# A change to a kernel

A Trainium2 kernel in raw Bass. Each change is traced through the code before it is run; then its result is given, and at the end why.

## The inputs

From the reference program:

~~~python
D_MODEL = 1024
BATCH = 1
SEQ = 512
DEPTH = 2
HEAD_DIM = 64
NSA_HEADS = 8
NSA_KV_GROUPS = 2
NSA_HPG = NSA_HEADS // NSA_KV_GROUPS
CMP_LEN = 32
CMP_STRIDE = 16
CMP_HIDDEN = 256
SEL_BLOCK = 64
SEL_TOPK = 16
WINDOW = 512
NSA_QBLOCK = 64
FORCE_BONUS = 1e4
GLA_HEADS = 4
GLA_DK = 32
GLA_DV = 64
GLA_RANK = 16
GLA_TAU = 16.0
GLA_CHUNK = 64
SG_GROUPS = 4
SG_CH = 64
SG_CHUNK = 128
NSA_W = NSA_HEADS * HEAD_DIM
GLA_W = GLA_HEADS * GLA_DV
SG_W = SG_GROUPS * SG_CH
D_MIX = NSA_W + GLA_W + SG_W
KV_W = NSA_KV_GROUPS * HEAD_DIM
IN_SIZES = (NSA_W, KV_W, KV_W, KV_W, KV_W, KV_W, KV_W, NSA_HEADS * 3,
            GLA_HEADS * GLA_DK, GLA_HEADS * GLA_DK, GLA_W, GLA_RANK, GLA_W, 2 * SG_W)
D_IN = sum(IN_SIZES)
D_FF = -(-8 * D_MODEL // (3 * 256)) * 256
ROPE_THETA = 10000.0
NORM_EPS = 1e-6
DEPTH_2 = 1
GRID_W = 64
CTX_LEN = 256
Q_BLOCK = 128
DIFF_HEADS = 4
DIFF_V_DIM = 2 * HEAD_DIM
DIFF_WIDTH = DIFF_HEADS * DIFF_V_DIM
GQA_Q_HEADS = 8
GQA_KV_HEADS = 2
def setup_inputs(seed=0):
    out = dict(first_inputs(seed))
    for name, value in second_inputs(seed + 1).items():
        if name != "x":
            out[name + "_2"] = value
    return out
def setup_inputs(seed=0):
    import zlib
    import numpy as np
    out = dict(_drawn_inputs(seed))
    spreads = {}
    factors = {'attn_norm': 4.719,
     'cmp_pos_k': 8.0,
     'cmp_pos_v': 3.573,
     'gla_b_up': 5.949,
     'gla_norm': 8.0,
     'sg_ln_g': 8.0,
     'sg_ln_b': 8.0,
     'ffn_norm': 4.953,
     'final_norm': 2.759,
     'b_mod_2': 6.382,
     'norm1_g_2': 8.0,
     'norm2_g_2': 8.0,
     'diff_lq1_2': 8.0,
     'diff_lk1_2': 8.0,
     'diff_lq2_2': 5.757,
     'diff_lk2_2': 3.771,
     'diff_subln_g_2': 8.0,
     'gqa_q_norm_g_2': 8.0,
     'gqa_k_norm_g_2': 8.0,
     'peer_wq_2': 3.835,
     'peer_subkeys_2': 3.808,
     'peer_u_2': 4.279,
     'peer_v_2': 3.805,
     'final_norm_g_2': 2.838}
    for name, (base, spread) in spreads.items():
        noise = np.random.default_rng([zlib.crc32(name.encode()), seed]).standard_normal(out[name].shape)
        drawn = base * np.exp(spread * noise) if base else spread * noise
        out[name] = __import__('jax').numpy.asarray(drawn.astype(out[name].dtype))
    for name, factor in factors.items():
        out[name] = (out[name] * factor).astype(out[name].dtype)
    return out
~~~

## The kernel

This version passes the check below. Parts that the changes do not touch are left out, as marked.

~~~python
import itertools
from contextlib import ExitStack
import numpy as np
import concourse.bass as bass
from concourse import mybir
F32 = mybir.dt.float32
F32R = mybir.dt.float32r
BF16 = mybir.dt.bfloat16
U32 = mybir.dt.uint32
ALU = mybir.AluOpType
ACT = mybir.ActivationFunctionType
AX_X = mybir.AxisListType.X
P = 128
D = 1024
KT = D // P
S = 512
ST = S // P
CTX = 256
HD = 64
DEPTH = 2
FF = 2816
FT = FF // P
NC_BLK = (S - 32) // 16 + 1
# ... lines 24 to 28 left out
Z_ROWS = 1280
T_VS, T_VW, T_GV, T_V, T_U, T_GR = 0, 128, 256, 512, 768, 1024
T_COLS = 1280
# ... lines 32 to 39 left out
def sbuf(nc, shape, dt):
    return nc.sbuf_tensor(f"sbuf{next(NAMES)}", shape, dt)
def psum(nc, shape, dt):
    return nc.psum_tensor(f"psum{next(NAMES)}", shape, dt)
class Sems:
    def __init__(self, nc, ctx):
        self.nc, self.ctx = nc, ctx
    def one(self, name, credit=0):
        handle = self.ctx.enter_context(self.nc.semaphore(f"{name}_{next(NAMES)}"))
        self.ctx.callback(self.nc.gpsimd.sem_clear, handle)
        if credit:
            self.nc.gpsimd.sem_inc(handle, credit)
        return handle
    def two(self, name, credit=0):
        return [self.one(name + "0", credit), self.one(name + "1", credit)]
# ... lines 55 to 64 left out
def split_products(nc, acc, kt, w_high, w_low, x_high, x_low, ready=None):
    for k in range(kt):
        if ready:
            ready(k)
        nc.tensor.matmul(acc, w_high(k), x_high(k), start=(k == 0), stop=False)
        nc.tensor.matmul(acc, w_high(k), x_low(k), start=False, stop=False)
        mm = nc.tensor.matmul(acc, w_low(k), x_high(k), start=False, stop=(k == kt - 1))
    return mm
# ... lines 73 to 81 left out
def load_all(nc, moves):
    with ExitStack() as ctx:
        landed = Sems(nc, ctx).one("copies_landed")
        block = ctx.enter_context(nc.Block())
        @block.sync
        def _(sp):
            for dst, src in moves:
                sp.dma_start(dst, src).then_inc(landed, 16)
            sp.wait_ge(landed, 16 * len(moves))
def rmsnorm(nc, C, src, gain, dst, n=S, shift=None, gain_src=None, high=None, low=None, then_load=None,
            src_landed=None, weights=None):
    with ExitStack() as ctx:
        sem = Sems(nc, ctx)
# ... lines 95 to 97 left out
        total = ctx.enter_context(psum(nc, [P, S], F32))
        squared, summed, rooted, inverted, scaled, done, highs, gain_landed = [
            sem.one(x) for x in ("squared", "summed", "rooted", "inverted", "scaled", "norm_done", "highs_made", "gain_landed")]
        block = ctx.enter_context(nc.Block())
        @block.sync
        def _(sp):
            if gain_src is not None:
                sp.dma_start(gain, gain_src).then_inc(gain_landed, 16)
            if then_load is not None:
                then_load(sp)
# ... lines 108 to 123 left out
        def _(pe):
            for k in range(KT):
                pe.wait_ge(squared, k + 1)
                mm = nc.tensor.matmul(total[:, :n], C.ones[:, :], squares[:, k, :n], start=(k == 0), stop=(k == KT - 1))
            mm.then_inc(summed, 1)
# ... lines 129 to 152 left out
def turn_and_project(nc, C, weight, src, x, gate=None):
    with ExitStack() as ctx:
        sem = Sems(nc, ctx)
        w = ctx.enter_context(sbuf(nc, [P, 2, D], F32))
        w_high, w_low = [ctx.enter_context(sbuf(nc, [P, 2, D], F32R)) for _ in range(2)]
        x_high, x_low = [ctx.enter_context(sbuf(nc, [P, KT, S], F32R)) for _ in range(2)]
        ps = ctx.enter_context(psum(nc, [P, 4, S], F32))
        acc = ctx.enter_context(psum(nc, [P, 2, S], F32))
        w_landed = sem.two("w_landed")
        turned, highs, lows, high_done, low_done, mm_done, added = [sem.one(x) for x in (
            "turned", "highs_made", "lows_made", "high_done", "low_done", "mm_done", "added")]
        block = ctx.enter_context(nc.Block())
        @block.sync
        def _(sp):
            for m in range(KT):
                if m >= 2:
                    sp.wait_ge(low_done, m - 1)
                sp.dma_start(w[:, m % 2, :], weight[m]).then_inc(w_landed[m % 2], 16)
# ... lines 171 to 220 left out
    blocks = 6 * D // S // DEPTH
# ... lines 222 to 225 left out
        sem = Sems(nc, ctx)
        w_high, w_low = [ctx.enter_context(sbuf(nc, [P, 2, FT * P], F32R)) for _ in range(2)]
        sums = ctx.enter_context(sbuf(nc, [P, 2, 2, S], F32))
        acc = ctx.enter_context(psum(nc, [P, 2, S], F32))
        total = ctx.enter_context(psum(nc, [P, S], F32))
        high_done, low_done, mm_done, added = [sem.one(x) for x in ("high_done", "low_done", "mm_done", "added")]
        part = lambda h: slice(h * FT * P // 2, (h + 1) * FT * P // 2)
        mod_landed, mixed, summed = sem.two("mod_landed"), sem.one("mixed"), sem.one("mod_summed")
        block = ctx.enter_context(nc.Block())
# ... lines 235 to 274 left out
        def _(act):
            for m in range(KT):
                act.wait_ge(w_landed, 16 * (m + 1))
                if m >= 2:
                    act.wait_ge(mm_done, m - 1)
                for h in range(2):
                    nc.scalar.activation(w_high[:, m % 2, part(h)], w[:, part(h)], ACT.Copy).then_inc(high_done, 1)
# ... lines 282 to 315 left out
    def __init__(self, nc, ctx, weight):
        assert FT % 2 == 0
        self.nc, self.weight = nc, weight
        sem = Sems(nc, ctx)
        self.w = ctx.enter_context(sbuf(nc, [P, 2, KT * P], F32))
        self.w_high, self.w_low = [ctx.enter_context(sbuf(nc, [P, 2, KT * P], F32R)) for _ in range(2)]
        self.w_landed, self.high_done = sem.two("w_landed"), sem.two("high_done")
        self.low_done, self.mm_done = sem.two("low_done", 1), sem.two("mm_done", 1)
    def load(self, sp):
        for j in range(2):
            sp.dma_start(self.w[:, j, :], self.weight[j, 0]).then_inc(self.w_landed[j], 16)
# ... lines 327 to 341 left out
        nc, w, w_high, w_low = self.nc, self.w, self.w_high, self.w_low
        w_landed, low_done, mm_done = self.w_landed, self.low_done, self.mm_done
# ... lines 344 to 358 left out
            def _(sp):
                def body(p, s):
                    for j in range(2):
                        sp.wait_ge(low_done[j], 2 * p + s + 2)
                        sp.dma_start(w[:, j, :], self.weight[j, 2 * p + s + 1]).then_inc(w_landed[j], 16)
                paired(sp, FT - 1, body)
                load_next(sp)
            @block.tensor
            def _(pe):
                def body(p, s):
                    pe.wait_ge(product[s], p + 1)
                    for j in range(2):
                        pe.wait_ge(low_done[j], 2 * p + s + 2)
                        split_products(nc, acc[:, 2 * s + j, :], KT, lambda k: w_high[:, j, k * P:(k + 1) * P],
                                       lambda k: w_low[:, j, k * P:(k + 1) * P], lambda k: h_high[:, k, :],
                                       lambda k: h_low[:, k, :]).then_inc(mm_done[j], 1)
                paired(pe, FT, body)
            @block.scalar
            def _(act):
                def gate(p, s, split_next):
                    split_next(0)
                    act.wait_ge(product[s], p + 1)
                    act.wait_ge(mm_done[0], 2 * p + s + 2)
                    nc.scalar.activation(sig[:, s, :], acc[:, 2 * s, :], ACT.Silu).then_inc(gated[s], 1)
                    split_next(1)
                ahead(act, self.high, gate)
# ... lines 385 to 400 left out
class Item:
    def __init__(self, q, k, v, kind, keys, first_q=False, first_k=False, first_v=False):
# ... lines 403 to 414 left out
    def blocks(self, t):
# ... lines 416 to 418 left out
class Rows:
    def __init__(self, tiles, high, low, n):
        self.tiles, self.high, self.low, self.n = tiles, high, low, n
        self.results, self.used = len(tiles), len(tiles) * KT * P
    def loads(self, w):
        return [(w[:, m * KT * P:(m + 1) * KT * P], tile[0]) for m, tile in enumerate(self.tiles)]
    def finish(self, m):
        return self.tiles[m][1]
class Cols:
    def __init__(self, weight, width, dst, high, low, n):
        self.weight, self.width, self.dst, self.high, self.low, self.n = weight, width, dst, high, low, n
        self.each = min(S // width, n // P)
        self.results, self.used = n // P // self.each, KT * width
# ... lines 432 to 435 left out
class Projection:
    Z = 4
    def __init__(self, nc, ctx, C, units, tables=(None, None, None), tables_landed=None, tables_need=0):
        self.nc, self.C, self.units = nc, C, units
        self.cos, self.sin, self.rot = tables
        self.tables_landed, self.tables_need = tables_landed, tables_need
        self.w = ctx.enter_context(sbuf(nc, [P, 2, max(x.used for x in units)], F32))
        self.w_landed = Sems(nc, ctx).two("w_landed")
        self.need, loaded = [], [0, 0]
        for u, unit in enumerate(units):
            loaded[u % 2] += len(unit.loads(self.w[:, u % 2, :]))
            self.need.append(16 * loaded[u % 2])
# ... lines 448 to 454 stand in the diff
        R = len(results)
        res0 = running([unit.results for unit in units])
        how = [units[u].finish(m) for u, m in results]
        norms, ropes = running(["norm" in x for x in how]), running(["rope" in x for x in how])
        first = lambda r: results[r][1] == 0
        with ExitStack() as ctx:
            sem = Sems(nc, ctx)
            sb = lambda shape, dt=F32: ctx.enter_context(sbuf(nc, shape, dt))
            w_high, w_low = [sb(list(w.shape), F32R) for _ in range(2)]
# ... lines 464 to 466 left out
            acc = ctx.enter_context(psum(nc, [P, 4, S], F32))
            total = ctx.enter_context(psum(nc, [P, 2, S], F32))
            turned = ctx.enter_context(psum(nc, [P, 2, S], F32))
            (high_done, low_done, mm_done, evacuated, squared, summed, rooted, inverted, normed, turn_done, cos_done, sin_done,
             roped) = [sem.one(x) for x in ("high_done", "low_done", "mm_done", "evacuated", "squared", "summed", "rooted",
                                            "inverted", "normed", "turn_done", "cos_done", "sin_done", "roped")]
            stored = [sem.one(f"stored{i}") for i in range(Z)]
            block = ctx.enter_context(nc.Block())
            def place(r):
# ... lines 476 to 479 left out
                rows = slice(m * unit.each * P, (m + 1) * unit.each * P)
# ... lines 481 to 486 left out
            def _(sp):
                def store(r):
# ... lines 489 to 492 left out
                    else:
                        sp.wait_ge(roped, ropes[r] + 1)
                    buffer, dst = place(r)
                    sp.dma_start(dst, buffer).then_inc(stored[r % Z], 16)
                for r in range(R):
                    u = results[r][0]
# ... lines 499 to 510 stand in the diff
            def _(pe):
                def products(r):
                    u, m = results[r]
                    unit, s = units[u], u % 2
# ... lines 515 to 541 left out
                def turn(r):
# ... lines 543 to 550 left out
                        pe.wait_ge(sin_done, i - 1)
                    nc.tensor.matmul(turned[:, i % 2, 0:n], self.rot[:, :], z[:, r % Z, 0:n],
                                     start=True, stop=True).then_inc(turn_done, 1)
# ... lines 554 to 559 stand in the diff
                        turn(r - 2)
            @block.scalar
            def _(act):
                def split(u):
                    used = units[u].used
                    act.wait_ge(self.w_landed[u % 2], self.need[u])
                    if u >= 2:
                        act.wait_ge(mm_done, res0[u - 1])
                    nc.scalar.activation(w_high[:, u % 2, 0:used], w[:, u % 2, 0:used], ACT.Copy).then_inc(high_done, 1)
                def evacuate(r):
                    n, i = width(r), norms[r]
                    act.wait_ge(mm_done, r + 1)
                    if "norm" in how[r]:
                        if i >= 2:
                            act.wait_ge(summed, i - 1)
                        nc.scalar.activation(sq[:, i % 2, 0:n], acc[:, r % 4, 0:n], ACT.Square).then_inc(squared, 1)
                    if r >= Z:
                        act.wait_ge(stored[r % Z], 16 * (r // Z))
                    nc.scalar.activation(z[:, r % Z, 0:n], acc[:, r % 4, 0:n], ACT.Copy).then_inc(evacuated, 1)
                def take_root(r):
# ... lines 580 to 583 left out
                    nc.scalar.activation(root[:, i % 2, 0:n], total[:, i % 2, 0:n], ACT.Sqrt, bias=C.eps[:, 0:1],
                                         scale=1.0 / HD).then_inc(rooted, 1)
                split(0)
                for r in range(R + 1):
                    if r < R:
# ... lines 589 to 594 stand in the diff
            def _(dve):
                def lower(u):
                    used = units[u].used
                    dve.wait_ge(high_done, u + 1)
                    nc.vector.tensor_tensor(w_low[:, u % 2, 0:used], w[:, u % 2, 0:used], w_high[:, u % 2, 0:used].bitcast(F32),
                                            ALU.subtract).then_inc(low_done, 1)
# ... lines 601 to 611 left out
                def rotate(r):
# ... lines 613 to 620 left out
                    dve.wait_ge(turn_done, i + 1)
                    nc.vector.tensor_tensor(t2[:, i % 2, 0:n], turned[:, i % 2, 0:n], self.sin[:, 0:n],
                                            ALU.mult).then_inc(sin_done, 1)
                    dve.wait_ge(cos_done, i + 1)
                    dve.wait_ge(sin_done, i + 1)
                    nc.vector.tensor_tensor(z[:, r % Z, 0:n], t1[:, i % 2, 0:n], t2[:, i % 2, 0:n], ALU.add).then_inc(roped, 1)
                lower(0)
# ... lines 628 to 633 stand in the diff
                        rotate(r - 2)
def warm_up(nc, C, bank):
    for _ in range(WARM):
        nc.tensor.matmul(bank[:, :], C.ident_r[:, :], C.ident_r[:, :].unsqueeze(1).to_broadcast([P, S // P, P]),
                         start=True, stop=True)
def attention(nc, C, items, q_src, k_src, v_src, n_q, n_k, n_v, keypad, dv, out, gates=None, own_mask=None, lam=None,
# ... lines 640 to 646 left out
    RING, LEAD = 3 if side else 4, 2
# ... lines 648 to 655 left out
    with ExitStack() as ctx:
        sem = Sems(nc, ctx)
        sb = lambda shape, dt=F32: ctx.enter_context(sbuf(nc, shape, dt))
# ... lines 659 to 685 left out
        block = ctx.enter_context(nc.Block())
# ... lines 687 to 691 left out
        def _(sp):
            for i in range(N):
# ... lines 694 to 703 left out
                        sp.wait_ge(q_lowered, n - RING + 1)
                    for half in range(2):
                        sp.dma_start(q_in[half * HD:(half + 1) * HD, r, :], q_src(x.q)).then_inc(q_landed[r], 16)
# ... lines 707 to 712 stand in the diff
        def _(pe):
            def raw(i, n):
                x = items[i]
# ... lines 716 to 1018 left out
        def _(pool):
# ... lines 1020 to 1031 left out
            def add(i, u):
# ... lines 1033 to 1037 left out
                nc.gpsimd.tensor_tensor(place, part[:, n % 2, :, :], place, ALU.add).then_inc(added, 1)
            for i in range(min(LEAD + 1, N)):
                lower(i)
            for i in range(N):
                if i + LEAD + 1 < N:
                    lower(i + LEAD + 1)
                if side:
                    for step in range(block0[i], block0[i + 1]):
                        side.pool(pool, step)
                    if i >= LEAD and adds_to(i - LEAD):
                        add(i - LEAD, 0)
                elif adds_to(i):
                    for u in range(HALVES):
                        add(i, u)
# ... lines 1052 to 1200 stand in the diff
        self.nc, self.C, self.A, self.l = nc, C, A, l
        self.zT, self.ztok, self.rank_d, self.out = zT, ztok, rank_d, out
        sem = Sems(nc, ctx)
        sb = lambda shape: ctx.enter_context(sbuf(nc, shape, F32))
# ... lines 1205 to 1218 left out
        self.bank = ctx.enter_context(psum(nc, [P, S], F32))
# ... lines 1220 to 1228 left out
        self.base = [3] + [8 + 6 * n for n in range(8)] + [55]
# ... lines 1230 to 1241 left out
    def load(self, sp):
        A, l, zT, ztok = self.A, self.l, self.zT, self.ztok
        tokens = lambda at, n: ztok[:, at:at + n].rearrange("(t p) c -> p t c", p=P)
        for dst, src in ((self.rank[:, :], self.rank_d), (self.wup[:, :], A["gla_up"][l]), (self.bup[:, :], A["gla_b"][l]),
                         (self.q[:, :], zT[Z_GQ:Z_GQ + P, :]), (self.k[:, :], zT[Z_GK:Z_GK + P, :])):
            sp.dma_start(dst, src).then_inc(self.up_landed, 16)
        for dst, src in ((self.vu, tokens(T_V, 512)), (self.w, A["sg_w"][l]), (self.sbias[:, :], A["sg_b"][l]),
                         (self.lng, A["sg_lng"][l].to_broadcast([P, 256])), (self.lnb, A["sg_lnb"][l].to_broadcast([P, 256])),
                         (self.causal[:, :], A["c_causal"])):
            sp.dma_start(dst, src).then_inc(self.sg_landed, 16)
        for dst, src in ((self.v[:, :, :], tokens(T_GV, 256)), (self.r[:, :, :], tokens(T_GR, 256)),
                         (self.mask[:, :, :], A["c_levels"]), (self.norm[:, :], A["gla_g"][l].to_broadcast([P, HD]))):
# ... lines 1254 to 1257 left out
        nc, H, DK, bank = self.nc, self.H, self.DK, self.bank
# ... lines 1259 to 1296 left out
        nc, C = self.nc, self.C
# ... lines 1298 to 1330 left out
        nc, bank, S_OUT = self.nc, self.bank, slice(768, 1024)
# ... lines 1332 to 1478 left out
        sem = Sems(nc, ctx)
        sb = lambda shape: ctx.enter_context(sbuf(nc, shape, F32))
        b = sb([P, 6 * KT])
        n1s, n2s, l, prod, tot, e = sb([P, KT]), sb([P, KT]), sb([P, 4, HD]), sb([P, 2, HD]), sb([P, 2]), sb([P, 2])
        landed, biased, done, exped = [sem.one(x) for x in ("landed", "biased", "dve_done", "exp_done")]
        block = ctx.enter_context(nc.Block())
        @block.sync
        def _(sp):
            sp.dma_start(b[:, :], bias).then_inc(landed, 16)
            sp.dma_start(n1s[:, :], n1).then_inc(landed, 16)
            sp.dma_start(n2s[:, :], n2).then_inc(landed, 16)
            for i in range(4):
                sp.dma_start(l[:, i, :], lqk[i].to_broadcast([P, HD])).then_inc(landed, 16)
# ... lines 1492 to 1508 left out
        def _(act):
            act.wait_ge(done, 5)
            nc.scalar.activation(e[:, :], tot[:, :], ACT.Exp).then_inc(exped, 1)
def turn(nc, C, count, src, take):
    with ExitStack() as ctx:
        sem = Sems(nc, ctx)
        ps = ctx.enter_context(psum(nc, [P, 4, S], F32))
        turned, taken = sem.one("turned"), sem.one("taken")
        block = ctx.enter_context(nc.Block())
        @block.tensor
        def _(pe):
            for i in range(count):
                if i >= 4:
                    pe.wait_ge(taken, i - 3)
                nc.tensor.transpose(ps[:, i % 4, 0:P], src(i), C.ident[:, :]).then_inc(turned, 1)
        @block.vector
        def _(dve):
            for i in range(count):
                dve.wait_ge(turned, i + 1)
                take(dve, i, ps[:, i % 4, 0:P]).then_inc(taken, 1)
class QueryPicks:
    T, Z, NEAR, KEPT = TOPK, 4, 4, 112
    def __init__(self, nc, ctx, C, A, high, low):
        self.nc, self.C, self.A, self.high, self.low = nc, C, A, high, low
        self.w = ctx.enter_context(sbuf(nc, [P, 2, 2 * KT * P], F32))
        self.w_landed = Sems(nc, ctx).two("w_landed")
    def load(self, sp, h):
        for m in range(2):
            sp.dma_start(self.w[:, h % 2, m * KT * P:(m + 1) * KT * P], self.A["wq"][2 * h + m]
                         ).then_inc(self.w_landed[h % 2], 16)
    def run(self, stream, ids, weights, iota, iota_landed):
        nc, C, A, w, T, Z, KEPT = self.nc, self.C, self.A, self.w, self.T, self.Z, self.KEPT
# ... lines 1541 to 1562 left out
            def _(sp):
                for h in range(PH):
                    if h >= 2:
                        sp.wait_ge(scored, h - 1)
                    for p in range(2):
                        sp.dma_start(kk[:, h % 2, p, :], A["keys"][2 * h + p]).then_inc(keys_landed[h % 2], 16)
                    if h + 2 < PH:
                        sp.wait_ge(low_done, h + 1)
                        self.load(sp, h + 2)
# ... lines 1572 to 1739 left out
RING = 8
# ... lines 1741 to 1743 left out
def peer_experts(nc, C, xT, hT, h_tok, stream, ids, weights, ut, u, v, u_in, y, x_d):
    DENSE = (ST - GT) * P
# ... lines 1746 to 1752 left out
    rows = [(xT, hT)[r // 4][:, r % 4 * 2:r % 4 * 2 + 2, :].rearrange("p k s -> p (k s)") for r in range(RING)]
# ... lines 1754 to 1764 left out
        sem = Sems(nc, ctx)
        sb = lambda shape, dt=F32: ctx.enter_context(sbuf(nc, shape, dt))
        odd = sb([P, D])
        u_high, u_low = sb([P, 2, D], F32R), sb([P, 2, D], F32R)
        h_high, h_low = sb([P, KT, DENSE], F32R), sb([P, KT, DENSE], F32R)
# ... lines 1770 to 1783 left out
        turned, copied, high_made, low_made, one_made, equal_made, parts_made, gates_begun, gates_made, gates_taken, a_made, gelu_done, w_made, y_made = [sem.one(x) for x in (
            "picks_turned", "picks_copied", "high_made", "low_made", "one_made", "equal_made", "parts_made", "gates_begun", "gates_made", "gates_taken", "a_made", "gelu_done", "w_made", "y_made")]
# ... lines 1786 to 1789 left out
        block = ctx.enter_context(nc.Block())
# ... lines 1791 to 2047 left out
    xT=(D, S), gains1=(DEPTH, P, KT), gains2=(DEPTH, P, KT), gain_end=(P, KT),
    w_fm=(DEPTH, Z_ROWS // P, P, D), w_tm=(DEPTH, D, T_COLS), w_small=(DEPTH, P, KT, 40),
    cw1=(DEPTH, 2, P, 16, 256), cw2=(DEPTH, 2, P, 2, HD), cpos=(DEPTH, 2, P, 16),
# ... lines 2051 to 2061 left out
def build(nc, A, out, stop=None):
    with ExitStack() as ctx:
        sb = lambda shape, dt=F32: ctx.enter_context(sbuf(nc, shape, dt))
        dram = lambda name, shape: nc.dram_tensor(name, shape, F32).ap()
# ... lines 2066 to 2071 left out
        with ExitStack() as c2:
            sem = Sems(nc, c2)
            landed, made, cond_landed = sem.one("consts_landed"), sem.one("consts_made"), sem.one("cond_landed")
# ... lines 2075 to 2078 left out
            def _(sp):
                for dst, name in ((C.ident, "c_ident"), (C.ones64, "c_ones64"), (mask_q, "c_mask_q"),
                                  (mask_k, "c_mask_k")):
                    sp.dma_start(dst[:, :], A[name]).then_inc(landed, 16)
                sp.dma_start(cond[:, :, :], A["cvec"]).then_inc(cond_landed, 16)
            @block.scalar
            def _(act):
                act.wait_ge(cond_landed, 16)
                nc.scalar.activation(C.cond[:, :, :], cond[:, :, :], ACT.Silu)
            @block.vector
            def _(dve):
# ... lines 2090 to 2092 left out
                nc.vector.tensor_copy(C.ident_b[:, :], C.ident[:, :]).then_inc(made, 1)
                nc.vector.tensor_copy(C.ident_r[:, :], C.ident[:, :]).then_inc(made, 1)
                nc.vector.tensor_copy(C.mask_q[:, :], mask_q[:, :]).then_inc(made, 1)
                nc.vector.tensor_copy(C.mask_k[:, :], mask_k[:, :]).then_inc(made, 1)
                nc.vector.tensor_scalar(C.neg_ident[:, :], C.ident[:, :], -1.0, None, ALU.mult).then_inc(made, 1)
        xT, hT, mod = sb([P, KT, S]), sb([P, KT, S]), sb([P, 6 * KT, 2])
# ... lines 2099 to 2103 left out
def store_x(nc, xT, hT, out, stop):
    moves = [(out[k * P:(k + 1) * P, :], (xT if stop == "b1" else hT)[:, k, :]) for k in range(KT)]
    load_all(nc, moves)
def block1(nc, A, C, xT, hT, mod, keep):
    dram = lambda name, shape: nc.dram_tensor(name, shape, F32).ap()
    zT, ztok = dram("zT", (Z_ROWS, S)), dram("ztok", (S, T_COLS))
# ... lines 2110 to 2120 stand in the diff
                gain, cos, sin, rot = sb([P, KT]), sb([P, S]), sb([P, S]), sb([P, P])
                h_high, h_low = sb([P, KT, S], F32R), sb([P, KT, S], F32R)
                tables_landed = Sems(nc, c2).one("tables_landed")
                ends = [("rope", roped[at:at + P, :]) for at in (0, 128, 256, 384)]
                ends += [("plain", zT[Z_KC:Z_KC + P, :]), ("plain", zT[Z_VC:Z_VC + P, :])]
# ... lines 2126 to 2152 stand in the diff
            def k_src(k):
                b, g = k // 2, k % 2
                return roped[krow[b] + g * HD:krow[b] + (g + 1) * HD, :] if b else kc_d[g]
# ... lines 2156 to 2159 left out
            attention(nc, C, items, lambda h: roped[h * HD:(h + 1) * HD, :], k_src, v_src, 8, 6, 6, S, HD, heads,
                      gates=gates, own_mask=(cmp_q, cmp_k), side=side)
            c2.close()
            turn_and_project(nc, C, A["w_out"][l], heads, xT)
        with ExitStack() as ctx:
            a_high, a_low = [ctx.enter_context(sbuf(nc, [P, FT, S], F32R)) for _ in range(2)]
            w_down, down_landed = ctx.enter_context(sbuf(nc, [P, FT * P], F32)), Sems(nc, ctx).one("w_down_landed")
            with ExitStack() as c2:
                gain, h_high, h_low = [c2.enter_context(sbuf(nc, *x)) for x in (([P, KT], F32), ([P, KT, S], F32R),
# ... lines 2169 to 2180 left out
def block2(nc, A, C, xT, hT, mod):
    dram = lambda name, shape: nc.dram_tensor(name, shape, F32).ap()
# ... lines 2183 to 2185 left out
    with ExitStack() as ctx:
# ... lines 2187 to 2190 left out
        with ExitStack() as c2:
            sb2 = lambda shape, dt=F32: c2.enter_context(sbuf(nc, shape, dt))
            cos, sin, rot, gqg, gkg = sb2([P, S]), sb2([P, S]), sb2([P, P]), sb2([P, 1]), sb2([P, 1])
            h_high, h_low = sb2([P, KT, S], F32R), sb2([P, KT, S], F32R)
# ... lines 2195 to 2368 left out
~~~

## The check

Each version is built for the chip and then run in the instruction-level simulator with its race detector on. The run must end, and the outputs must be finite and agree with the reference within bounds. A version can fail by a data race, a semaphore race, a deadlock, NaN or inf, wrong values, a read of memory that it has not written, or a refusal by the build. The simulator fills memory that was never written with NaN and refuses most reads of bytes that still belong to an earlier tile. The race detector takes semaphore waits and drains, with what follows from them, as order. Queue order serves between TensorE's matmuls and transposes, except in the row-tile case below; on another engine it does not order a compute instruction's write after an earlier compute instruction's read, whatever the distance. It also counts as data races, when nothing orders them, two engines on one PSUM bank and 32-partition quadrant, reads included; two matmuls from different row tiles of one tiling mode into one bank and quadrant; and two Pool instructions in which different Q7 cores both read or both write the same 16 partitions, the cores being counted from each operand's start partition. A wait on an engine's compute instruction covers its earlier compute instructions. Most reads of SBUF or PSUM bytes last written under another tensor's name are refused, padding included.

## Change 1, to the kernel above

~~~diff
--- before.py
+++ after.py
@@ -448,7 +448,7 @@
     def load(self, sp, u):
         for dst, src in self.units[u].loads(self.w[:, u % 2, :]):
             sp.dma_start(dst, src).then_inc(self.w_landed[u % 2], 16)
-    def run(self, load_next=None):
+    def run(self, front=None):
         nc, C, units, w, Z = self.nc, self.C, self.units, self.w, self.Z
         U = len(units)
         results = [(u, m) for u, unit in enumerate(units) for m in range(unit.results)]
@@ -499,12 +499,14 @@
                     if first(r) and u + 2 < U:
                         sp.wait_ge(low_done, u + 1)
                         self.load(sp, u + 2)
-                    if load_next is not None and r == R // 2:
-                        load_next(sp)
                     if r >= 3:
                         store(r - 3)
+                    if front is not None:
+                        front.sync(sp, r, stored)
                 for r in range(max(0, R - 3), R):
                     store(r)
+                if front is not None:
+                    front.last_sync(sp)
                 for s in range(min(Z, R)):
                     sp.wait_ge(stored[s], 16 * ((R - 1 - s) // Z + 1))
             @block.tensor
@@ -554,6 +556,8 @@
                 for r in range(R + 2):
                     if r < R:
                         products(r)
+                    if front is not None:
+                        front.tensor(pe, r, total, self.rot)
                     if 1 <= r < R + 1 and "norm" in how[r - 1]:
                         head_sums(r - 1)
                     if r >= 2 and "rope" in how[r - 2]:
@@ -589,6 +593,8 @@
                         if first(r) and results[r][0] + 1 < U:
                             split(results[r][0] + 1)
                         evacuate(r)
+                    if front is not None:
+                        front.scalar(act, r, total)
                     if r >= 1 and "norm" in how[r - 1]:
                         take_root(r - 1)
             @block.vector
@@ -628,6 +634,8 @@
                 for r in range(R + 2):
                     if r < R and first(r) and results[r][0] + 1 < U:
                         lower(results[r][0] + 1)
+                    if front is not None:
+                        front.vector(dve, r, total)
                     if 1 <= r < R + 1 and "norm" in how[r - 1]:
                         normalise(r - 1)
                     if r >= 2 and "rope" in how[r - 2]:
@@ -707,6 +715,8 @@
                 if x.first_v:
                     at = v[0:x.keys, x.v, 0, 0:dv] if x.keys < P else v[:, x.v, 0:x.kt, 0:dv]
                     sp.dma_start(at, v_src(x.v)).then_inc(v_landed[x.v], 16)
+                if i == LEAD and side:
+                    side.load(sp)
                 if i == 0 and wide:
                     sp.dma_start(gain[:, :], subln.to_broadcast([P, P])).then_inc(gain_landed, 16)
         @block.tensor
@@ -1052,149 +1062,176 @@
             if side:
                 for i in range(N - LEAD, N):
                     add(i, 0)
-def cast_masks(nc, src_q, src_k, cmp_q, cmp_k):
+def load_and_cast(nc, moves, src_q, src_k, cmp_q, cmp_k):
     with ExitStack() as ctx:
         sem = Sems(nc, ctx)
         q, k = ctx.enter_context(sbuf(nc, [P, ST, 32], F32)), ctx.enter_context(sbuf(nc, [32, S], F32))
-        landed, cast = sem.one("landed"), sem.one("cast")
+        landed, moved, cast = sem.one("landed"), sem.one("moved"), sem.one("cast")
         block = ctx.enter_context(nc.Block())
         @block.sync
         def _(sp):
             sp.dma_start(q[:, :, :], src_q).then_inc(landed, 16)
             sp.dma_start(k[:, :], src_k).then_inc(landed, 16)
+            for dst, src in moves:
+                sp.dma_start(dst, src).then_inc(moved, 16)
+            sp.wait_ge(moved, 16 * len(moves))
         @block.vector
         def _(dve):
             dve.wait_ge(landed, 32)
             nc.vector.tensor_copy(cmp_q[:, :, :], q[:, :, :]).then_inc(cast, 1)
             nc.vector.tensor_copy(cmp_k[:, :], k[:, :]).then_inc(cast, 1)
-def gates_and_rank(nc, C, weight, h, gates, rank_d):
-    with ExitStack() as ctx:
+class FrontWork:
+    def __init__(self, nc, ctx, C, A, l, zT, w1_first, gates, rank_d, kc_d, vc_d, h_high, h_low):
+        self.nc, self.C, self.A, self.l, self.zT, self.gates, self.rank_d = nc, C, A, l, zT, gates, rank_d
+        self.kc_d, self.vc_d, self.h_high, self.h_low = kc_d, vc_d, h_high, h_low
+        nb = NC_BLK
         sem = Sems(nc, ctx)
-        w = ctx.enter_context(sbuf(nc, [P, KT, 40], F32))
-        g, r = [ctx.enter_context(sbuf(nc, [40, S], F32)) for _ in range(2)]
-        acc = ctx.enter_context(psum(nc, [P, S], F32))
-        turned = ctx.enter_context(psum(nc, [P, ST, 24], F32))
-        landed, mm_done, made, turn_done, stored = [
-            sem.one(x) for x in ("w_landed", "mm_done", "made", "turn_done", "stored")]
-        block = ctx.enter_context(nc.Block())
-        @block.sync
-        def _(sp):
-            sp.dma_start(w[:, :, :], weight).then_inc(landed, 16)
-            sp.wait_ge(made, 2)
-            sp.dma_start(rank_d, r[24:40, :]).then_inc(stored, 16)
-            sp.wait_ge(stored, 16)
-        @block.tensor
-        def _(pe):
-            pe.wait_ge(landed, 16)
-            for k in range(KT):
-                mm = nc.tensor.matmul(acc[0:40, :], w[:, k, :], h[:, k, :], start=(k == 0), stop=(k == KT - 1))
-            mm.then_inc(mm_done, 1)
-            pe.wait_ge(made, 1)
-            for t in range(ST):
-                mm = nc.tensor.transpose(turned[:, t, :], g[0:24, t * P:(t + 1) * P], C.ident[0:24, 0:24])
-            mm.then_inc(turn_done, 1)
-        @block.scalar
-        def _(act):
-            act.wait_ge(mm_done, 1)
-            nc.scalar.activation(g[:, :], acc[0:40, :], ACT.Sigmoid).then_inc(made, 1)
-            nc.scalar.activation(r[:, :], acc[0:40, :], ACT.Copy).then_inc(made, 1)
-            act.wait_ge(turn_done, 1)
-            nc.scalar.activation(gates[:, :, :], turned[:, :, :], ACT.Copy)
-def compress(nc, C, A, l, zT, w1s, w1_landed, kc_d, vc_d, load_next):
-    nb = NC_BLK
-    with ExitStack() as ctx:
-        sem = Sems(nc, ctx)
-        sb = lambda shape: ctx.enter_context(sbuf(nc, shape, F32))
-        raw, w2s, poss = sb([P, 4, S]), sb([P, 2, 2, HD]), sb([P, 2, 16])
-        blocks, hidt = sb([P, 2, 16, 2 * nb]), sb([2 * nb, 2, 256])
-        hid = sb([P, 4, 2 * nb])
-        rot, kc_cos, kc_sin = sb([P, P]), sb([HD, 2 * nb]), sb([HD, 2 * nb])
-        kc, kcos, ksin, kout, vc = sb([HD, 2 * nb]), sb([HD, 2 * nb]), sb([HD, 2 * nb]), sb([HD, 2 * nb + 1]), sb([nb, 2, HD])
-        acc = ctx.enter_context(psum(nc, [P, 2, S], F32))
-        acct = ctx.enter_context(psum(nc, [P, S], F32))
-        acck = ctx.enter_context(psum(nc, [P, 2, S], F32))
-        landed, hid_mm, blocks_made, hidt_made, hid_turned, hid_made, kc_mm, kc_copied, turned, vc_mm, dve_done, roped, vc_made, stored = [
-            sem.one(x) for x in ("landed", "hid_mm", "blocks_made", "hidt_made", "hid_turned", "hid_made", "kc_mm", "kc_copied", "turned",
-                                 "vc_mm", "parts_made", "roped", "vc_made", "stored")]
-        block = ctx.enter_context(nc.Block())
-        @block.sync
-        def _(sp):
-            n = 0
+        sb = lambda shape, dt=F32: ctx.enter_context(sbuf(nc, shape, dt))
+        self.w, self.w_high, self.w_low = sb([P, KT, 40]), sb([P, KT, 40], F32R), sb([P, KT, 40], F32R)
+        self.g, self.r = sb([40, S]), sb([40, S])
+        self.w1s = (w1_first, sb([P, 16, 256]))
+        self.raw, self.w2s, self.poss = sb([P, 4, S]), sb([P, 2, 2, HD]), sb([P, 2, 16])
+        self.blocks, self.hidt, self.hid = sb([P, 2, 16, 2 * nb]), sb([2 * nb, 2, 256]), sb([P, 4, 2 * nb])
+        self.kc_cos, self.kc_sin = sb([HD, 2 * nb]), sb([HD, 2 * nb])
+        self.kc, self.kcos, self.ksin = sb([HD, 2 * nb]), sb([HD, 2 * nb]), sb([HD, 2 * nb])
+        self.kout, self.vc = sb([HD, 2 * nb + 1]), sb([nb, 2, HD])
+        (self.small_landed, self.w1_landed, self.raw_landed, self.small_high, self.small_low, self.gates_mm, self.made,
+         self.gates_turned, self.gates_taken, self.hid_mm, self.blocks_made, self.hidt_made, self.hid_turned, self.hid_made,
+         self.kc_mm, self.kc_copied, self.turned, self.vc_mm, self.parts_made, self.roped, self.vc_made, self.stored) = [
+            sem.one(x) for x in (
+                "small_landed", "w1_landed", "raw_landed", "small_high", "small_low", "gates_mm", "made", "gates_turned",
+                "gates_taken", "hid_mm", "blocks_made", "hidt_made", "hid_turned", "hid_made", "kc_mm", "kc_copied", "turned",
+                "vc_mm", "parts_made", "roped", "vc_made", "stored")]
+    def load(self, sp):
+        A, l = self.A, self.l
+        sp.dma_start(self.w[:, :, :], A["w_small"][l]).then_inc(self.small_landed, 16)
+        for j in range(2):
+            sp.dma_start(self.w2s[:, j, :, :], A["cw2"][l][j]).then_inc(self.w1_landed, 16)
+            sp.dma_start(self.poss[:, j, :], A["cpos"][l][j]).then_inc(self.w1_landed, 16)
+            sp.dma_start(self.w1s[j] if j == 0 else self.w1s[1][:, :, :], A["cw1"][l, j]).then_inc(self.w1_landed, 16)
+        for dst, src in ((self.kc_cos, "c_kcos"), (self.kc_sin, "c_ksin")):
+            sp.dma_start(dst[:, :], A[src]).then_inc(self.w1_landed, 16)
+    def sync(self, sp, r, stored):
+        if r == 7:
             for j in range(2):
+                sp.wait_ge(stored[j], 16)
                 base = (Z_KC, Z_VC)[j]
                 for g in range(2):
-                    rows = zT[base + g * HD:base + (g + 1) * HD, :]
-                    sp.dma_start(raw[0:HD, 2 * j + g, :], rows).then_inc(landed, 16)
-                    sp.dma_start(raw[HD:P, 2 * j + g, 0:S - 1], rows[:, 1:S]).then_inc(landed, 16)
-                sp.dma_start(w2s[:, j, :, :], A["cw2"][l][j]).then_inc(landed, 16)
-                sp.dma_start(poss[:, j, :], A["cpos"][l][j]).then_inc(landed, 16)
-            for dst, src in ((rot, "c_rot"), (kc_cos, "c_kcos"), (kc_sin, "c_ksin")):
-                sp.dma_start(dst[:, :], A[src]).then_inc(landed, 16)
-            load_next(sp)
-            sp.wait_ge(roped, 2)
-            for g in range(2):
-                sp.dma_start(kc_d[g], kout[:, g * nb:(g + 1) * nb + 1]).then_inc(stored, 16)
-            sp.wait_ge(vc_made, 1)
-            for g in range(2):
-                sp.dma_start(vc_d[g], vc[:, g, :]).then_inc(stored, 16)
-            sp.wait_ge(stored, 64)
-        @block.tensor
-        def _(pe):
+                    rows = self.zT[base + g * HD:base + (g + 1) * HD, :]
+                    sp.dma_start(self.raw[0:HD, 2 * j + g, :], rows).then_inc(self.raw_landed, 16)
+                    sp.dma_start(self.raw[HD:P, 2 * j + g, 0:S - 1], rows[:, 1:S]).then_inc(self.raw_landed, 16)
+            sp.wait_ge(self.made, 2)
+            sp.dma_start(self.rank_d, self.r[24:40, :]).then_inc(self.stored, 16)
+    def last_sync(self, sp):
+        nb = NC_BLK
+        sp.wait_ge(self.vc_made, 1)
+        for g in range(2):
+            sp.dma_start(self.vc_d[g], self.vc[:, g, :]).then_inc(self.stored, 16)
+        sp.wait_ge(self.roped, 2)
+        for g in range(2):
+            sp.dma_start(self.kc_d[g], self.kout[:, g * nb:(g + 1) * nb + 1]).then_inc(self.stored, 16)
+        sp.wait_ge(self.stored, 80)
+    def tensor(self, pe, r, banks, rot):
+        nc, C, nb = self.nc, self.C, NC_BLK
+        if r == 2:
+            pe.wait_ge(self.small_low, 1)
+            split_products(nc, banks[0:40, 0, :], KT, lambda k: self.w_high[:, k, :], lambda k: self.w_low[:, k, :],
+                           lambda k: self.h_high[:, k, :], lambda k: self.h_low[:, k, :]).then_inc(self.gates_mm, 1)
+        if r == 5:
+            pe.wait_ge(self.made, 2)
+            for t in range(ST):
+                mm = nc.tensor.transpose(banks[:, 1, t * 24:(t + 1) * 24], self.g[0:24, t * P:(t + 1) * P],
+                                         C.ident[0:24, 0:24])
+            mm.then_inc(self.gates_turned, 1)
+        if r in (12, 13):
+            j = r - 12
+            if j == 0:
+                pe.wait_ge(self.w1_landed, 16 * 8)
+            else:
+                pe.wait_ge(self.gates_taken, 1)
+            pe.wait_ge(self.blocks_made, 16 * (j + 1))
+            for ch in range(16):
+                w1 = self.w1s[j][:, ch, :]
+                mm = nc.tensor.matmul(banks[0:2 * nb, j, 0:256], self.blocks[:, j, ch, :], w1,
+                                      start=(ch == 0), stop=(ch == 15))
+            mm.then_inc(self.hid_mm, 1)
+        if r == 15:
+            pe.wait_ge(self.hidt_made, 2)
             for j in range(2):
-                pe.wait_ge(w1_landed[j], 16)
-                pe.wait_ge(blocks_made, 16 * (j + 1))
-                for ch in range(16):
-                    mm = nc.tensor.matmul(acc[0:2 * nb, j, 0:256], blocks[:, j, ch, :], w1s[j][:, ch, :],
-                                          start=(ch == 0), stop=(ch == 15))
-                mm.then_inc(hid_mm, 1)
-            for j in range(2):
-                pe.wait_ge(hidt_made, j + 1)
                 for m in range(2):
                     at = (2 * j + m) * 2 * nb
-                    mm = nc.tensor.transpose(acct[:, at:at + 2 * nb], hidt[:, j, m * P:(m + 1) * P],
+                    mm = nc.tensor.transpose(banks[:, 0, at:at + 2 * nb], self.hidt[:, j, m * P:(m + 1) * P],
                                              C.ident[0:2 * nb, 0:2 * nb])
-            mm.then_inc(hid_turned, 1)
-            pe.wait_ge(hid_made, 1)
+            mm.then_inc(self.hid_turned, 1)
+        if r == 17:
+            pe.wait_ge(self.hid_made, 1)
             for m in range(2):
-                mm = nc.tensor.matmul(acck[0:HD, 0, 0:2 * nb], w2s[:, 0, m, :], hid[:, m, :], start=(m == 0), stop=(m == 1))
-            mm.then_inc(kc_mm, 1)
+                mm = nc.tensor.matmul(banks[0:HD, 1, 0:2 * nb], self.w2s[:, 0, m, :], self.hid[:, m, :],
+                                      start=(m == 0), stop=(m == 1))
+            mm.then_inc(self.kc_mm, 1)
             for g in range(2):
                 for m in range(2):
-                    mm = nc.tensor.matmul(acck[0:nb, 1, g * HD:(g + 1) * HD], hid[:, 2 + m, g * nb:(g + 1) * nb],
-                                          w2s[:, 1, m, :], start=(m == 0), stop=(m == 1))
-            mm.then_inc(vc_mm, 1)
-            pe.wait_ge(kc_copied, 1)
-            nc.tensor.matmul(acck[0:HD, 0, 128:128 + 2 * nb], rot[0:HD, 0:HD], kc[:, :], start=True,
-                             stop=True).then_inc(turned, 1)
-        @block.scalar
-        def _(act):
-            for j in range(2):
-                act.wait_ge(hid_mm, j + 1)
-                nc.scalar.activation(hidt[:, j, :], acc[0:2 * nb, j, 0:256], ACT.Gelu_apprx_tanh).then_inc(hidt_made, 1)
-            act.wait_ge(hid_turned, 1)
-            nc.scalar.activation(hid[:, :, :], acct[:, 0:8 * nb].rearrange("p (i n) -> p i n", i=4),
-                                 ACT.Copy).then_inc(hid_made, 1)
-            act.wait_ge(kc_mm, 1)
-            nc.scalar.activation(kc[:, :], acck[0:HD, 0, 0:2 * nb], ACT.Copy).then_inc(kc_copied, 1)
-            act.wait_ge(vc_mm, 1)
-            nc.scalar.activation(vc[:, :, :], acck[0:nb, 1, 0:2 * HD].rearrange("p (g d) -> p g d", g=2),
-                                 ACT.Copy).then_inc(vc_made, 1)
-        @block.vector
-        def _(dve):
-            nc.vector.memset(kout[:, 2 * nb:2 * nb + 1], 0.0).then_inc(roped, 1)
-            dve.wait_ge(landed, 16 * 15)
-            for j in range(2):
-                for ch in range(16):
-                    nc.vector.tensor_scalar(blocks[:, j, ch, :].rearrange("p (g n) -> p g n", g=2),
-                                            raw[:, 2 * j:2 * j + 2, 2 * ch:2 * ch + 16 * (nb - 1) + 1:16],
-                                            poss[:, j, ch:ch + 1], None, ALU.add).then_inc(blocks_made, 1)
-            dve.wait_ge(kc_copied, 1)
-            nc.vector.tensor_tensor(kcos[:, :], kc[:, :], kc_cos[:, :], ALU.mult).then_inc(dve_done, 1)
-            dve.wait_ge(turned, 1)
-            nc.vector.tensor_tensor(ksin[:, :], acck[0:HD, 0, 128:128 + 2 * nb], kc_sin[:, :],
-                                    ALU.mult).then_inc(dve_done, 1)
-            dve.wait_ge(dve_done, 2)
-            nc.vector.tensor_tensor(kout[:, 0:2 * nb], kcos[:, :], ksin[:, :], ALU.add).then_inc(roped, 1)
+                    mm = nc.tensor.matmul(banks[0:nb, 0, g * HD:(g + 1) * HD],
+                                          self.hid[:, 2 + m, g * nb:(g + 1) * nb], self.w2s[:, 1, m, :],
+                                          start=(m == 0), stop=(m == 1))
+            mm.then_inc(self.vc_mm, 1)
+        if r == 19:
+            pe.wait_ge(self.kc_copied, 1)
+            nc.tensor.matmul(banks[0:HD, 1, 128:128 + 2 * nb], rot[0:HD, 0:HD], self.kc[:, :], start=True,
+                             stop=True).then_inc(self.turned, 1)
+    def scalar(self, act, r, banks):
+        nc, nb = self.nc, NC_BLK
+        if r == 0:
+            act.wait_ge(self.small_landed, 16)
+            nc.scalar.activation(self.w_high[:, :, :], self.w[:, :, :], ACT.Copy).then_inc(self.small_high, 1)
+        if r == 3:
+            act.wait_ge(self.gates_mm, 1)
+            nc.scalar.activation(self.g[:, :], banks[0:40, 0, :], ACT.Sigmoid).then_inc(self.made, 1)
+            nc.scalar.activation(self.r[:, :], banks[0:40, 0, :], ACT.Copy).then_inc(self.made, 1)
+        if r == 6:
+            act.wait_ge(self.gates_turned, 1)
+            nc.scalar.activation(self.gates[:, :, :], banks[:, 1, 0:96].rearrange("p (t c) -> p t c", t=ST),
+                                 ACT.Copy).then_inc(self.gates_taken, 1)
+        if r in (13, 14):
+            j = r - 13
+            act.wait_ge(self.hid_mm, j + 1)
+            nc.scalar.activation(self.hidt[:, j, :], banks[0:2 * nb, j, 0:256],
+                                 ACT.Gelu_apprx_tanh).then_inc(self.hidt_made, 1)
+        if r == 16:
+            act.wait_ge(self.hid_turned, 1)
+            nc.scalar.activation(self.hid[:, :, :], banks[:, 0, 0:8 * nb].rearrange("p (i n) -> p i n", i=4),
+                                 ACT.Copy).then_inc(self.hid_made, 1)
+        if r == 18:
+            act.wait_ge(self.kc_mm, 1)
+            nc.scalar.activation(self.kc[:, :], banks[0:HD, 1, 0:2 * nb], ACT.Copy).then_inc(self.kc_copied, 1)
+            act.wait_ge(self.vc_mm, 1)
+            nc.scalar.activation(self.vc[:, :, :], banks[0:nb, 0, 0:2 * HD].rearrange("p (g d) -> p g d", g=2),
+                                 ACT.Copy).then_inc(self.vc_made, 1)
+    def vector(self, dve, r, banks):
+        nc, nb = self.nc, NC_BLK
+        if r == 0:
+            nc.vector.memset(self.kout[:, 2 * nb:2 * nb + 1], 0.0).then_inc(self.roped, 1)
+        if r == 1:
+            dve.wait_ge(self.small_high, 1)
+            nc.vector.tensor_tensor(self.w_low[:, :, :], self.w[:, :, :], self.w_high[:, :, :].bitcast(F32),
+                                    ALU.subtract).then_inc(self.small_low, 1)
+        if r in (9, 10, 11, 12):
+            if r == 9:
+                dve.wait_ge(self.raw_landed, 16 * 8)
+                dve.wait_ge(self.w1_landed, 16 * 8)
+            j = (r - 9) // 2
+            for ch in range((r - 9) % 2 * 8, (r - 9) % 2 * 8 + 8):
+                nc.vector.tensor_scalar(self.blocks[:, j, ch, :].rearrange("p (g n) -> p g n", g=2),
+                                        self.raw[:, 2 * j:2 * j + 2, 2 * ch:2 * ch + 16 * (nb - 1) + 1:16],
+                                        self.poss[:, j, ch:ch + 1], None, ALU.add).then_inc(self.blocks_made, 1)
+        if r == 19:
+            dve.wait_ge(self.kc_copied, 1)
+            nc.vector.tensor_tensor(self.kcos[:, :], self.kc[:, :], self.kc_cos[:, :], ALU.mult).then_inc(self.parts_made, 1)
+            dve.wait_ge(self.turned, 1)
+            nc.vector.tensor_tensor(self.ksin[:, :], banks[0:HD, 1, 128:128 + 2 * nb], self.kc_sin[:, :],
+                                    ALU.mult).then_inc(self.parts_made, 1)
+            dve.wait_ge(self.parts_made, 2)
+            nc.vector.tensor_tensor(self.kout[:, 0:2 * nb], self.kcos[:, :], self.ksin[:, :], ALU.add).then_inc(self.roped, 1)
 class SideBranches:
     H, DK, LEVELS = 4, 32, [1] + GLA_LEVELS
     def __init__(self, nc, ctx, C, A, l, zT, ztok, rank_d, scratch, out):
@@ -2110,11 +2147,13 @@
     roped = dram("roped", (768, S))
     rank_d = dram("rank", (16, S))
     kc_d, vc_d = dram("kc", (2, HD, NC_BLK + 1)), dram("vc", (2, NC_BLK, HD))
-    load_all(nc, [(xT[:, k, :], A["xT"][k * P:(k + 1) * P, :]) for k in range(KT)])
     gates = keep.enter_context(sbuf(nc, [P, ST, 24], F32))
+    cmp_q, cmp_k = [keep.enter_context(sbuf(nc, x, BF16)) for x in ([P, ST, 32], [32, S])]
+    load_and_cast(nc, [(xT[:, k, :], A["xT"][k * P:(k + 1) * P, :]) for k in range(KT)], A["c_cmp_q"], A["c_cmp_k"],
+                  cmp_q, cmp_k)
     with nc.Fori(0, DEPTH) as l:
         with ExitStack() as ctx:
-            heads, w1_landed = ctx.enter_context(sbuf(nc, [P, ST, D], F32)), Sems(nc, ctx).two("w1_landed")
+            heads = ctx.enter_context(sbuf(nc, [P, ST, D], F32))
             w1_first = heads[:, :, :].rearrange("p t (a c) -> p (t a) c", c=256)
             with ExitStack() as c2:
                 sb = lambda shape, dt=F32: c2.enter_context(sbuf(nc, shape, dt))
@@ -2126,27 +2165,21 @@
                 ends += [("rope", roped[at:at + P, :]) for at in (512, 640)]
                 ends += [("plain", zT[Z_GQ:Z_GQ + P, :]), ("plain", zT[Z_GK:Z_GK + P, :])]
                 made = [(A["w_fm"][l][i], how, None, dst) for i, (how, dst) in enumerate(ends)]
-                units = [Rows(made[i:i + 2], h_high, h_low, S) for i in range(0, 10, 2)]
+                units = [Rows(made[i:i + 2], h_high, h_low, S) for i in (4, 0, 2, 6, 8)]
                 units += [Cols(A["w_tm"][l][:, c:c + 256], 256, ztok[:, c:c + 256], h_high, h_low, S)
                           for c in range(0, T_COLS, 256)]
                 projection = Projection(nc, c2, C, units, (cos, sin, rot), tables_landed, 48)
+                front = FrontWork(nc, c2, C, A, l, zT, w1_first, gates, rank_d, kc_d, vc_d, h_high, h_low)
                 def load_ahead(sp):
                     projection.load(sp, 0)
                     projection.load(sp, 1)
                     for dst, src in ((cos, "c_cos"), (sin, "c_sin"), (rot, "c_rot")):
                         sp.dma_start(dst[:, :], A[src]).then_inc(tables_landed, 16)
+                    front.load(sp)
                 rmsnorm(nc, C, xT, gain[:, :], hT, gain_src=A["gains1"][l], high=h_high, low=h_low, then_load=load_ahead)
-                projection.run(lambda sp: sp.dma_start(w1_first, A["cw1"][l, 0]).then_inc(w1_landed[0], 16))
-            gates_and_rank(nc, C, A["w_small"][l], hT, gates, rank_d)
+                projection.run(front)
             c2 = ctx.enter_context(ExitStack())
             side = SideBranches(nc, c2, C, A, l, zT, ztok, rank_d, hT, heads)
-            with ExitStack() as c3:
-                w1_second = c3.enter_context(sbuf(nc, [P, 16, 256], F32))
-                nc.sync.dma_start(w1_second[:, :, :], A["cw1"][l, 1]).then_inc(w1_landed[1], 16)
-                compress(nc, C, A, l, zT, (w1_first, w1_second), w1_landed, kc_d, vc_d, side.load)
-            sb = lambda shape, dt=F32: c2.enter_context(sbuf(nc, shape, dt))
-            cmp_q, cmp_k = sb([P, ST, 32], BF16), sb([32, S], BF16)
-            cast_masks(nc, A["c_cmp_q"], A["c_cmp_k"], cmp_q, cmp_k)
             items = [Item(h, 2 * b + h // 4, 2 * b + h // 4, kind, keys, b == 0, h % 4 == 0, h % 4 == 0)
                      for b, kind, keys in ((0, "small", NC_BLK), (1, "causal", S), (2, "causal", S)) for h in range(8)]
             krow, vcol = (None, 512, 640), (None, T_VS, T_VW)
~~~

### Trace

1. Hunks in order.
- `run`: parameter `load_next` becomes `front`.
- Sync loop: adds `front.sync(sp, r, stored)` after `store(r - 3)`, and `front.last_sync(sp)` after the tail stores.
- PE, ACT and DVE loops: add `front.tensor`, `front.scalar`, `front.vector`, each given PSUM `total` (`[P, 2, S]` fp32, two banks).
- `attention`: `side.load(sp)` at `i == LEAD` (2).
- `cast_masks` becomes `load_and_cast` with `moved`. `gates_and_rank` and `compress` fold into `FrontWork`; five private banks (`acc`, `acct`, `acck`) become banks 0 and 1 of `total`.
- `block1`: `cmp_q`, `cmp_k` move to `keep`; units reorder to `(4, 0, 2, 6, 8)`; `front.load` joins `load_ahead`.

2. Loop range. Five `Rows` units give 10 results. Each `Cols` has `each = min(512 // 256, 4) = 2` and `results = 4 // 2 = 2`; five give 10. R = 20. PE and DVE run r = 0..21, ACT r = 0..20, SP r = 0..19, so every hook value (0 to 19) fires. The printed `ends` hold only "rope" and "plain", so the projection's norm path leaves `total` to the front work.

3. Reads of `zT` in `sync`. With unit 4 first, r = 0 is `Z_KC` and r = 1 is `Z_VC`, stored on `stored[0]` and `stored[1]`. At r = 7 SP has issued stores 0..4, so `stored[0]` has stores 0 and 4. Can store 4 fill `sp.wait_ge(stored[0], 16)`? Store 4 follows `evacuate(4)`, which holds `act.wait_ge(stored[r % Z], 16 * (r // Z))` = 16; the first 16 therefore belong to store 0. The store's own wait is partly left out. Store 5 is not issued until r = 8, so `stored[1]` is store 1 alone.

4. Counts. `w1_landed`: 3 × 2 + 2 = 8 DMAs, waited at 128. `raw_landed`: 2 × 2 × 2 = 8, waited at 128. `self.stored`: 1 + 2 + 2 = 5, waited at 80. `blocks_made`: r = 9, 10 give j = 0, r = 11, 12 give j = 1, eight each; waits are 16 and 32. `raw[HD:P, ., 511]` is never written; the highest column read is 30 + 480 = 510.

5. Bank 0 through time.
- PE r = 2 writes `banks[0:40, 0, :]` after `small_low`; ACT r = 3 reads twice, `made` reaches 2.
- PE r = 5 waits `made >= 2`, so PE r = 12, which writes `banks[0:62, 0, 0:256]`, comes after both reads.
- ACT r = 13 reads it after `hid_mm >= 1`. PE r = 15 waits `hidt_made >= 2` before transposing into columns 0..247.
- ACT r = 16 reads after `hid_turned`; PE r = 17 waits `hid_made` before the `vc` matmuls into `banks[0:31, 0, 0:128]`. The two groups run one after the other, g = 0 closing before g = 1 starts.
- ACT r = 18 reads after `vc_mm`. Each handover has its wait.

6. Bank 1 through time. PE r = 5 transposes into columns 0..95; ACT r = 6 reads after `gates_turned`; PE r = 13 waits `gates_taken`. ACT r = 14 reads after `hid_mm >= 2`; PE r = 17 is behind `hidt_made >= 2` from r = 15. The `kc` group writes `banks[0:64, 1, 0:62]`; ACT reads after `kc_mm`. At that time PE may still run the `vc` matmuls, but those target bank 0. PE r = 19 waits `kc_copied` before writing columns 128..189; ACT's `vc` copy may overlap it, on bank 0 only. DVE reads after `turned`, by which point ACT's bank 1 read is complete through `kc_copied`. The Trainium skill, "PSUM — Partial Sum Buffer", requires guarding per bank and quadrant rather than per address, and these waits do that.

7. Row tiles. The r = 5 transposes (24 rows), r = 15 transposes (62 rows) and r = 19 matmul (64 rows) all start at partition 0, so they share one row tile. The r = 17 matmuls contract over 128 rows.

8. Deadlock, by loop position.
- PE r = 2 needs DVE r = 1, which needs ACT r = 0; ACT r = 0 follows `evacuate(0)`, needing only `products(0)`.
- SP r = 7 needs `made >= 2` from ACT r = 3, which follows `split(2)` at r = 2; unit 2 was loaded at SP r = 0.
- DVE r = 9 waits on loads issued at SP r = 7, which follows `store(4)`, needing `roped` from `rotate(4)` at DVE r = 6. `lower(5)` is at r = 8.
- PE r = 12 needs DVE r = 10 (after `lower(6)`, needing `split(6)` at ACT r = 10 and SP's load at r = 8). `turn(9)` is at PE r = 11, and `rotate(8)` follows the front hook at DVE r = 10.
- PE r = 13 needs DVE r = 12: `lower(7)` needs `split(7)` at ACT r = 12, which waits `mm_done >= res0[6]` = 12, met by `products(11)`; unit 7 loads at SP r = 10.
- PE r = 15, 17, 19 need ACT r = 14, 16, 18, each behind evacuations of earlier products and stores 10, 12, 14 at most. SP issues `store(14)` at r = 17.
No cycle forms.

9. `rot` at PE r = 19: the front hook does not wait on `tables_landed`. `turn(2)` at PE r = 4 reads `self.rot` first, and `tables_need` = 48 is passed; the wait line in `turn` is left out.

10. Operands. `split_products` now uses an F32R stationary `[128, 40]` and output on 40 partitions from 0, 512 columns, one bank. Are 40 columns legal for float32r? The Trainium skill, "PSUM — Partial Sum Buffer", notes that float32r matmuls force the full column group and reports a 70-column output run with that group, without a refusal; it gives no width limit. `w_high` comes from ACT and `w_low` from DVE under their own names, ordered by `small_high` and `small_low`. Split precision replaces fp32 from `hT`, losing only the low × low term.

11. SBUF per partition during projection, in KiB. Printed before: `xT`, `hT`, `heads` 48; `h_high`, `h_low` 32; cos, sin, rot 4.5; `w`, `w_high`, `w_low` 48. Front adds 3.75 + 4 + 16 + 8 + 1.1 + 7.75 + 2 + 1 + about 2 = 45.6; `cmp_q`, `cmp_k` 1.25. That is about 179.4 against about 208. The lines for `z`, `sq`, `t1`, `t2`, `root` and the constants are left out, so the total cannot be formed. `cmp_k` now also stays through later phases, a small growth.

12. Removed blocks. `side.load` ran in `compress`, whose block end separated it from `attention`. It now issues at SP item 2; `up_landed` and `sg_landed` take the increments of its first two loops, and the third loop's increment and the consumers' waits are left out. The old `compress` ended on `stored >= 64` only, so those loads already depended on their own semaphores. Its sources `zT`, `ztok`, `rank_d` are complete at the projection's final waits. Whether SP items 0 and 1 wait on side work is left out; with `RING` 3 the printed `q_lowered` wait concerns later queries. `w1_first` in `heads` is loaded in the rmsnorm block, after the previous layer's projection blocks ended. `load_and_cast` waits `moved >= 128`.

13. Weighing. No printed line shows a race, a miscount or a cycle. The riskiest new access is the PE write to bank 1 at r = 19 beside ACT's reads, closed by `pe.wait_ge(self.kc_copied, 1)` with the `vc` copy on bank 0. Open risks rest on unseen lines: SBUF space, then the side waits in `attention`. The forecast is a pass.

Verdict before the run: it passes the check (chance of passing: 66 in 100).

### Result

The version passed the check. It also gave the right result on a Trainium2 chip.

## Why change 1 passed

A near version failed with a data race:

~~~text
PsumBankConflict: PSUM bank conflict (core 0): Activation READ(psum96) and the earlier PE WRITE(psum96) both use PSUM bank 4, partitions 0-31, and nothing orders them: the earlier instruction is PE instruction #500 and engine Activation is only synchronized with PE instructions through #490.
Prior Instruction I-962 :  PE Matmult out=[dt.float32@psum96_set+256:[[1024, 62], [1, 256]]] in=[dt.float32@sbuf43_set+2304:[[4096, 128], [1, 256]], dt.float32@sbuf47_set+1550:[[1984, 128], [1, 62]]] start_tensor_calc=False stop_tensor_calc=False tile_size=(128, 64) tile_position=(0, 0) 
[cut]
~~~

From that version to this one (the hunks that bear on the fault; 3 others are left out):

~~~diff
--- before.py
+++ after.py
@@ -1148,17 +1148,18 @@
             if j == 0:
                 pe.wait_ge(self.w1_landed, 16 * 8)
+            else:
+                pe.wait_ge(self.gates_taken, 1)
             pe.wait_ge(self.blocks_made, 16 * (j + 1))
             for ch in range(16):
                 w1 = self.w1s[j][:, ch, :]
-                mm = nc.tensor.matmul(banks[0:2 * nb, 0, j * 256:(j + 1) * 256], self.blocks[:, j, ch, :], w1,
+                mm = nc.tensor.matmul(banks[0:2 * nb, j, 0:256], self.blocks[:, j, ch, :], w1,
                                       start=(ch == 0), stop=(ch == 15))
             mm.then_inc(self.hid_mm, 1)
         if r == 15:
             pe.wait_ge(self.hidt_made, 2)
-            pe.wait_ge(self.gates_taken, 1)
             for j in range(2):
                 for m in range(2):
                     at = (2 * j + m) * 2 * nb
-                    mm = nc.tensor.transpose(banks[:, 1, at:at + 2 * nb], self.hidt[:, j, m * P:(m + 1) * P],
+                    mm = nc.tensor.transpose(banks[:, 0, at:at + 2 * nb], self.hidt[:, j, m * P:(m + 1) * P],
                                              C.ident[0:2 * nb, 0:2 * nb])
             mm.then_inc(self.hid_turned, 1)
@@ -1195,15 +1196,15 @@
             j = r - 13
             act.wait_ge(self.hid_mm, j + 1)
-            nc.scalar.activation(self.hidt[:, j, :], banks[0:2 * nb, 0, j * 256:(j + 1) * 256],
+            nc.scalar.activation(self.hidt[:, j, :], banks[0:2 * nb, j, 0:256],
                                  ACT.Gelu_apprx_tanh).then_inc(self.hidt_made, 1)
         if r == 16:
             act.wait_ge(self.hid_turned, 1)
-            nc.scalar.activation(self.hid[:, :, :], banks[:, 1, 0:8 * nb].rearrange("p (i n) -> p i n", i=4),
+            nc.scalar.activation(self.hid[:, :, :], banks[:, 0, 0:8 * nb].rearrange("p (i n) -> p i n", i=4),
                                  ACT.Copy).then_inc(self.hid_made, 1)
         if r == 18:
             act.wait_ge(self.kc_mm, 1)
-            nc.scalar.activation(self.kc[:, :], banks[0:HD, 1, 256:256 + 2 * nb], ACT.Copy).then_inc(self.kc_copied, 1)
+            nc.scalar.activation(self.kc[:, :], banks[0:HD, 1, 0:2 * nb], ACT.Copy).then_inc(self.kc_copied, 1)
             act.wait_ge(self.vc_mm, 1)
-            nc.scalar.activation(self.vc[:, :, :], banks[0:nb, 1, 384:512].rearrange("p (g d) -> p g d", g=2),
+            nc.scalar.activation(self.vc[:, :, :], banks[0:nb, 0, 0:2 * HD].rearrange("p (g d) -> p g d", g=2),
                                  ACT.Copy).then_inc(self.vc_made, 1)
     def vector(self, dve, r, banks):
~~~

The risk sits in `FrontWork`, which folds the private PSUM tensors of `gates_and_rank` and `compress` into the two banks of `total`. The deciding rule, from the check and the Trainium skill, "PSUM — Partial Sum Buffer": two engines may not use one bank and 32-partition quadrant unordered, even at disjoint columns.

The near version wrote both hidden groups into bank 0, `banks[0:2 * nb, 0, j * 256:(j + 1) * 256]`. The message's PE matmul writes `psum96` at offset 256 on 62 partitions: the j = 1 group of r = 13. The message is cut before the Activation read; by the printed lines the only ScalarE read of bank 0 left unordered against that group is the j = 0 Gelu, which waits only `act.wait_ge(self.hid_mm, j + 1)` = 1 and so covers the first group alone. The skill page reports a collision error and wrong reads for such a pair; no chip run of the near version is shown.

This version writes `banks[0:2 * nb, j, 0:256]`, one bank per group. That puts j = 1 in bank 1, last read by the `gates` copy, so `pe.wait_ge(self.gates_taken, 1)` moves to r = 13. The removed `compress` was safe the same way, with `acc[0:2 * nb, j, 0:256]`.

The trace in hindsight. The forecast was right. Steps 5 and 6 decided it: they walk each bank and name the wait at every handover from a read to the next write, including `gates_taken` at r = 13.

Step 1 is false in "five private banks (`acc`, `acct`, `acck`) become banks 0 and 1": those are five, but `gates_and_rank` also gave up `acc` and `turned`, so seven. Step 8 is false in naming `turn(9)` and `rotate(8)`: after the reorder, results 8 and 9 are the "plain" `Z_GQ` and `Z_GK`, so neither call runs.

Steps 3, 9, 11 and 12 rested on left-out lines; step 10 had no stated width rule for float32r. The pass settles SBUF space, the 40-column float32r operand, the wait before `rot` and the side waits in `attention`.

To carry over. When several PSUM tensors are folded into a few shared banks, list every access per bank and quadrant in loop order, and check that each ScalarE or VectorE read cannot overlap the next matmul group in that bank. Disjoint columns do not separate them; another bank or a wait does.
